# A change to a kernel

A Trainium2 kernel in raw Bass. Each change is traced through the code before it is run; then its result is given, and at the end why.

## The inputs

From the reference program:

~~~python
D_MODEL = 1024
BATCH = 1
SEQ = 512
DEPTH = 2
CTX_LEN = 256
GRID_W = 64
D_MIX = D_MODEL
W_ATTN = D_MIX // 4
W_FOURIER = D_MIX // 4
W_CONV = D_MIX // 4
W_POOL = D_MIX // 4
HEAD_DIM = 64
N_Q_HEADS = W_ATTN // HEAD_DIM
N_KV_HEADS = 2
Q_PER_KV = N_Q_HEADS // N_KV_HEADS
N_FOURIER_HEADS = 4
FOURIER_HEAD_DIM = W_FOURIER // N_FOURIER_HEADS
CONV_WIDTH = 31
POOL_WINDOWS = (2, 4, 8, 16)
POOL_GROUP = W_POOL // len(POOL_WINDOWS)
D_FF = -(-(8 * D_MODEL) // (3 * 256)) * 256
ROPE_THETA = 10000.0
Q_BLOCK = 128
EPS = 1e-6
ATTN_SCALE = HEAD_DIM ** -0.5
OFF_Q = 0
OFF_K = OFF_Q + N_Q_HEADS * HEAD_DIM
OFF_V = OFF_K + N_KV_HEADS * HEAD_DIM
OFF_F = OFF_V + N_KV_HEADS * HEAD_DIM
OFF_C = OFF_F + W_FOURIER
OFF_P = OFF_C + 2 * W_CONV
D_IN = OFF_P + W_POOL
RET_HEADS = 8
RET_DK = 64
RET_DV = 128
RET_CHUNK = 128
CONV_W = 1024
CONV_K = 3
MLA_HEADS = 8
MLA_NOPE = 128
MLA_ROPE = 64
MLA_DV = 128
Q_LORA = 384
KV_LORA = 256
ATTN_BLOCK = 128
ROPE_BASE = 10000.0
def setup_inputs(seed=0):
    out = dict(first_inputs(seed))
    for name, value in second_inputs(seed + 1).items():
        if name != "x":
            out[name + "_2"] = value
    return out
def setup_inputs(seed=0):
    import zlib
    import numpy as np
    out = dict(_drawn_inputs(seed))
    spreads = {}
    factors = {'g_norm1': 3.294,
     'q_norm_g': 8.0,
     'k_norm_g': 8.0,
     'conv_dw_b': 4.54,
     'conv_ln_g': 6.771,
     'conv_ln_b': 6.039,
     'pool_scale': 5.072,
     'post_norm_2': 3.716,
     'even_conv_b_2': 30.727,
     'ret_gn_2': 6.412,
     'q_a_norm_2': 8.0,
     'kv_a_norm_2': 4.925}
    for name, (base, spread) in spreads.items():
        noise = np.random.default_rng([zlib.crc32(name.encode()), seed]).standard_normal(out[name].shape)
        drawn = base * np.exp(spread * noise) if base else spread * noise
        out[name] = __import__('jax').numpy.asarray(drawn.astype(out[name].dtype))
    for name, factor in factors.items():
        out[name] = (out[name] * factor).astype(out[name].dtype)
    return out
~~~

## The kernel

This version passes the check below. Parts that the changes do not touch are left out, as marked.

~~~python
from contextlib import ExitStack
import numpy as np
import concourse.bass as bass
from concourse import mybir
F32 = mybir.dt.float32
F32R = mybir.dt.float32r
I32 = mybir.dt.int32
ALU = mybir.AluOpType
ACT = mybir.ActivationFunctionType
AX = mybir.AxisListType
P = 128
NX, NC = 512, 256
NT = NX + NC
DC = 8
FH = 11
EPS = 1e-6
RAW = 4
SBUF_END = 229312
# ... lines 19 to 26 left out
class Gemm:
    def __init__(self, name, kc, n, j0, at):
        self.name, self.kc, self.n, self.j0, self.at = name, kc, n, j0, at
def plan():
    gemms, used = [], {}
    j = 0
    for name, kc, n in (
        [x for l in range(2) for x in (
            (f"win{l}", 8, 13), (f"wout{l}", 8, 8),
# ... lines 36 to 42 stand in the diff
        j += n
    return gemms
GEMMS = plan()
GEMM = {g.name: g for g in GEMMS}
MOD_FIRST = 16
MOD_ALL = 40
MOD_STARTS = (0, MOD_FIRST, 40, 62, 70, 92)
JMOD = GEMM["wout0"].j0 + 2
# ... lines 51 to 57 left out
def _par_layout():
    at = 0
# ... lines 60 to 73 left out
def _con_layout():
    at = 0
# ... lines 76 to 81 left out
def wait(eng, sem, value):
    if isinstance(value, int) and value <= 0:
        return
    eng.wait_ge(sem, value)
def build_program(nc, d):
    stack = ExitStack()
    with stack:
        base = nc.sbuf_base
        top = [(base + 63) // 64 * 64]
        def at(name, shape, dt, offset):
            return nc.alloc_sbuf_tensor_at(name, [P, shape], dt, offset=offset)
# ... lines 93 to 97 left out
        X = Xf[:, :].rearrange("p (c t) -> p c t", c=DC)
        xhi_t, xlo_t = sb("operand_hi", DC * NT, F32R), sb("operand_lo", DC * NT, F32R)
        XH = xhi_t[:, :].rearrange("p (c t) -> p c t", c=DC)
        XL = xlo_t[:, :].rearrange("p (c t) -> p c t", c=DC)
# ... lines 102 to 106 left out
        cosT, sinT = sb("cosT", NX), sb("sinT", NX)
# ... lines 108 to 111 left out
        region = top[0]
        silu_c = at("silu_c", 2 * DC * P, F32, SBUF_END - 8 * DC * P)
        mod_half = [cosT, sinT]
        def pa(name):
            a, w = PAR[name]
            return par[:, a:a + w]
        def co(name):
            a, w = CON[name]
            return con[:, a:a + w]
# ... lines 121 to 136 left out
        wf = smallw[:, 0:512].rearrange("p (k m) -> p k m", k=2)
        wpw = smallw[:, 512:1024].rearrange("p (k m) -> p k m", k=2)
        wpl = smallw[:, 1024:1280].rearrange("p (k m) -> p k m", k=2)
        zone = top[0] = max(top[0], region + 24 * NX * 4)
        W = [sb(f"work{s}", NT) for s in range(8)]
# ... lines 142 to 148 stand in the diff
        HL = hlo_t[:, :].rearrange("p (c t) -> p c t", c=FH)
        fsilu, fh = sb("ffn_silu", NT), sb("ffn_h", NT)
        endB = top[0]
        phase()
        QK = sb("ret_qk", 8 * NX)[:, :].rearrange("p (c t) -> p c t", c=8)
        VE = sb("ret_v", 4 * 1024)[:, :].rearrange("p (b f) -> p b f", b=4)
        RT = sb("ret_r", 8 * NX)[:, :].rearrange("p (c t) -> p c t", c=8)
        MH = at("mix_hi", 8 * NX, F32R, region)[:, :].rearrange("p (c t) -> p c t", c=8)
        ML = at("mix_lo", 8 * NX, F32R, region + 8 * NX * 4)[:, :].rearrange("p (c t) -> p c t", c=8)
        Y = at("layer_y", 8 * NX, F32, region + 16 * NX * 4)[:, :].rearrange("p (c t) -> p c t", c=8)
        assert zone >= top[0]
        decay = [at(f"decay{s}", NX, F32, zone + s * NX * 4) for s in range(2)]
        scT = [at(f"scoresT{s}", 1280, F32, zone + (2 * NX + 1280 * s) * 4) for s in range(2)]
        ce_c, ce_u, ce_y, ce_s, ce_z = (at(n, NX + 2, F32, zone + i * 2112) for i, n in enumerate(("ce_c", "ce_u", "ce_y", "ce_s", "ce_z")))
# ... lines 163 to 166 left out
        VO = sb("v_lat", 4 * 1024)[:, :].rearrange("p (b f) -> p b f", b=4)
        SG = sb("silu_gate", 8 * NX)[:, :].rearrange("p (c t) -> p c t", c=8)
        QR = X[:, :, NX:NT]
        kr = sb("k_rope", NX)
# ... lines 171 to 182 stand in the diff
        M0, M1, MM = ps("misc0", 1024), ps("misc1", 512), ps("misc2", 512)
        def sem(name):
            return stack.enter_context(nc.semaphore(name))
        raw_landed = [sem(f"raw_landed{s}") for s in range(RAW)]
        hi_ready, lo_ready = sem("hi_ready"), sem("lo_ready")
        panel_done = sem("panel_done")
        bank_free = [sem("bank_free0"), sem("bank_free1")]
        mod_step, afac_ready, c_ready, c_landed = sem("mod_step"), sem("afac_ready"), sem("c_ready"), sem("c_landed")
        half_landed = [sem("half_landed0"), sem("half_landed1")]
        par_landed, x_landed, small_landed = sem("par_landed"), sem("x_landed"), sem("small_landed")
        rope_landed, out_landed = sem("rope_landed"), sem("out_landed")
        sq_ready, sq_used, sd_ready, rs_ready = sem("sq_ready"), sem("sq_used"), sem("sd_ready"), sem("rs_ready")
        square_ready, square_added = sem("square_ready"), sem("square_added")
        t_ready = sem("t_ready")
        operand_hi, operand_lo = sem("operand_hi"), sem("operand_lo")
# ... lines 198 to 204 stand in the diff
        probs_ready, probsT_ready, probsT_copied, pv_done = (
            sem("probs_ready"), sem("probsT_ready"), sem("probsT_copied"), sem("pv_done"))
        gated = sem("gated")
        ln_sum, ln_centered, ln_scaled, ln_act, pool_ready = (
            sem("ln_sum"), sem("ln_centered"), sem("ln_scaled"), sem("ln_act"), sem("pool_ready"))
        h_hi, h_lo = sem("h_hi"), sem("h_lo")
        decay_landed, ret_scores, ret_masked, ret_pv, ret_copied, ret_normed = (
            [sem("decay_landed0"), sem("decay_landed1")], sem("ret_scores"), sem("ret_masked"), sem("ret_pv"), sem("ret_copied"), sem("ret_normed"))
        ce_tick, trig = sem("ce_tick"), sem("trig")
        def where(g, i, u):
            jj = g.j0 + u
# ... lines 216 to 227 left out
        def freed(eng, j):
            wait(eng, bank_free[j % 2], j // 2 + 1)
# ... lines 230 to 253 left out
        def _(sp):
# ... lines 255 to 257 left out
            def mod_panel(k):
# ... lines 259 to 263 left out
                sp.dma_start(raw[r % RAW][:, 0:DC * P], d["wmod"][k]).then_inc(raw_landed[r % RAW], 16)
            def panels(name, first=0, stop=None):
                g = GEMM[name]
                def body(i, u):
# ... lines 268 to 277 left out
                    sp.dma_start(raw[slot][:, 0:g.kc * P], d[f"w{g.kc}"][g.at + 4 * i + u]).then_inc(raw_landed[slot], 16)
# ... lines 279 to 281 left out
            sp.dma_start(X[:, :, :], d["xt"]).then_inc(x_landed, 16)
# ... lines 283 to 293 left out
            for c in range(DC):
                sp.wait_ge(resid_ready, DC + c + 1)
                sp.dma_start(d["out"][:, c, :], X[:, c, 0:NX]).then_inc(out_landed, 16)
            sp.wait_ge(out_landed, 16 * DC)
# ... lines 298 to 308 left out
        def _(pe):
            n = dict(sq=0, inst=0, op=0, rope=0, unit=0, turn=0, added=0, direct=0, spread=0)
            xh, xl = (lambda k: XH[:, k, :]), (lambda k: XL[:, k, :])
            def big(name, xh, xl, width, ready=0, after=None, ready_sem=operand_lo):
                g = GEMM[name]
                def body(i, u):
                    j, b, used, _, _ = where(g, i, u)
                    p = 4 * i + u
                    pe.wait_ge(lo_ready, j + 1)
                    wait(pe, bank_free[b], used)
                    first = isinstance(p, int) and p == 0
                    tw = width(p) if callable(width) else width
                    segs = [s for s in SEGS if s[0] < tw]
                    for k in range(g.kc):
                        if first:
                            wait(pe, ready_sem, ready - g.kc + k + 1)
                        for q, (w, a) in enumerate(((whi, xh(k)), (whi, xl(k)), (wlo, xh(k)))):
                            for t0, tn in segs:
                                mm = pe.matmul(G[b][:, t0:t0 + tn], w[b][:, k * P:(k + 1) * P], a[:, t0:t0 + tn],
                                               start=(k == 0 and q == 0), stop=(k == g.kc - 1 and q == 2))
                    mm.then_inc(panel_done, 1)
                    if after is not None:
                        after(p)
                each_panel(pe, g, body)
            def sum_squares(nchunks, width, sq_tiles, by_head=False, total=None):
                h, nb = (2, width // P) if by_head else (1, width // P)
                sel = co("half") if by_head else ones[:, 0:1]
                wait(pe, sd_ready, n["inst"])
                if total is not None:
                    n["added"] += DC - 1
                    pe.wait_ge(square_added, n["added"])
                for c in range(nchunks):
                    if total is None:
                        n["direct"] += 1
                        pe.wait_ge(sq_ready, n["direct"])
                    square = sq_tiles[n["sq"] % 2] if total is None else total
                    for tb in range(nb):
                        mm = pe.matmul(MM[:, h * tb:h * tb + h], square[:, tb * P:(tb + 1) * P], sel,
                                       start=(c == 0 and tb == 0), stop=(c == nchunks - 1 and tb == nb - 1),
                                       skip_group_check=True)
                    mm.then_inc(sq_used, 1)
                    n["sq"] += 1
                n["inst"] += 1
            def spread_roots(width, sq_tiles, free=None):
                pe.wait_ge(rs_ready, n["spread"] + 1)
                if free is not None:
                    free()
                r = sq_tiles[2 + n["spread"] % 2]
                for tb in range(width // P):
                    mm = pe.transpose(M0[:, tb * P:(tb + 1) * P], r[:, tb * P:(tb + 1) * P], ident)
                mm.then_inc(rb_ready, 1)
                n["spread"] += 1
            def rms(nchunks, width, sq_tiles, by_head=False, free=None, total=None):
                sum_squares(nchunks, width, sq_tiles, by_head, total)
                spread_roots(width, sq_tiles, free)
# ... lines 364 to 378 left out
            def rotate(chunk, perm):
                wait(pe, rope_done, n["rope"])
                o = M1[:, 0:NX] if len(chunk.shape) == 2 else M1[:, 0:NX].rearrange("p (a t) -> p a t", a=2)
                pe.matmul(o, perm, chunk, start=True, stop=True).then_inc(rot_ready, 1)
                n["rope"] += 1
# ... lines 384 to 420 left out
            for l in range(2):
# ... lines 422 to 427 left out
                def qk_norm(p, l=l):
                    if 2 <= p - 3 <= 5:
                        sum_squares(1, win_width(l, p - 1), W, True)
                    if 2 <= p - 4 <= 5:
                        spread_roots(win_width(l, p - 2), W, lambda: wait(pe, qk_normed, 4 * l + p - 6))
# ... lines 433 to 444 left out
                nb = width // P
                fb = 6 * l
                for tb in range(nb):
                    wait(pe, ft_copied, fb + tb - 1)
                    for c in range(2):
                        mm = pe.matmul(M0[:, 512 * (tb % 2) + 256 * c:512 * (tb % 2) + 256 * c + 256],
                                       PR[:, c, tb * P:(tb + 1) * P], dftd, start=True, stop=True)
                    mm.then_inc(ft_ready, 1)
                freed(pe, g.j0 + g.n - 1)
# ... lines 454 to 466 stand in the diff
                for m in range(2):
                    small_product(l, lambda k, m: wf[:, k, m * P:(m + 1) * P], lambda k, s: PR[:, k, segs[s][0]:segs[s][0] + segs[s][1]],
                                  segs, 2, m)
                wait(pe, operand_lo, n["op"])
                pe.wait_ge(rope_done, n["rope"])
# ... lines 472 to 499 left out
                for half in range(2):
                    big(f"fin{l}{half}", xh, xl, width, ready=n["op"])
                    big(f"fout{l}{half}", lambda k: HH[:, k, :], lambda k: HL[:, k, :], width,
                        ready=FH * (2 * l + half + 1), ready_sem=h_lo)
# ... lines 504 to 506 left out
            def turn_value(name, j):
                freed(pe, j)
                turn((vfD if name == "ov" else vfE)[j % 2], NX // P, lambda: wait(pe, turn_copied, n["turn"] - 1))
# ... lines 510 to 516 left out
            pe.wait_ge(rope_done, n["rope"])
# ... lines 518 to 536 left out
            def head_norm(p):
                if 1 <= p <= 7:
                    spread_roots(NX, W, lambda: wait(pe, ret_normed, p))
                if p <= 6:
                    sum_squares(1, NX, W)
            sum_squares(1, NX, W)
            spread_roots(NX, W)
            sum_squares(1, NX, W)
            big("eg", xh, xl, NX, ready=n["op"], after=lambda p: head_norm(p + 1))
            n["op"] += 8
            big("eout0", lambda k: MH[:, k, :], lambda k: ML[:, k, :], NX, ready=n["op"])
            big("econv", xh, xl, NX, ready=n["op"])
            n["op"] += 8
            big("eout1", lambda k: MH[:, k, :], lambda k: ML[:, k, :], NX, ready=n["op"])
            rms(1, NX, W, total=W[1])
# ... lines 552 to 568 stand in the diff
            pe.wait_ge(rope_done, n["rope"])
            def score2(unit, o):
                h, q0, _, nk = unit
                part = slice(64 * (h % 2), 64 * (h % 2) + 64)
                yield pe.matmul(o[:, 0:nk], QN[:, h, q0:q0 + P], KN[:, h, 0:nk], start=True, stop=False)
                piece = QR[part, 2 * (h // 2) + q0 // 256, q0 % 256:q0 % 256 + P]
                yield pe.matmul(o[:, 0:nk], piece, kr[part, 0:nk], start=False, stop=True)
            attention(units2, score2, lambda h, kb: VO[:, kb, h * P:(h + 1) * P],
                      lambda h, q0: (M1, MM)[h % 2][:, q0:q0 + P], (dprobs, dprobsT), 2)
            big("oout", xh, xl, NX, ready=n["op"])
            rms(1, NX, WY, total=WY[1])
        @block.scalar
        def _(act):
            n = dict(sq=0, squared=0, added=0, inst=0, op=0, mp=0, t=0, unit=0, turn=0)
            eps = co("eps")
            def high(j_static, rnd):
# ... lines 585 to 588 left out
                nc.scalar.activation(whi[j_static % 2][:, 0:w], raw[j_static % RAW][:, 0:w], ACT.Copy).then_inc(hi_ready, 1)
            def stage(name, evac=None, after=None):
                g = GEMM[name]
                def body(i, u):
                    j, b, _, _, _ = where(g, i, u)
                    act.wait_ge(panel_done, j + 1)
                    if evac is not None:
                        evac(i, u, G[b], bank_free[b])
                    js = g.j0 + u + (4 * i if isinstance(i, int) else 4)
                    high(js + 2, (g.j0 + u + 2) // RAW + i + ring_shift(js + 2))
                    if after is not None:
                        after(i, u)
                each_panel(act, g, body)
            def rms(sources, width, Wt, ready):
                for c, src in enumerate(sources):
                    ready(c)
                    wait(act, sq_used, n["sq"] - 1)
                    nc.scalar.activation(Wt[n["sq"] % 2][:, 0:width], src, ACT.Square).then_inc(sq_ready, 1)
                    n["sq"] += 1
            def square(c, src, width, tile, total, ready):
# ... lines 609 to 611 left out
                nc.scalar.activation((total if c == 0 else tile)[:, 0:width], src, ACT.Square).then_inc(square_ready, 1)
                n["added"] += c > 0
                n["sq"] += c == DC - 1
            def root(width, dim, heads=1):
                act.wait_ge(sq_used, n["sq"])
                wait(act, rs_ready, n["inst"] - 1)
                k, a = heads * width // P, 12 * (n["inst"] % 2)
                nc.scalar.activation(rootT[:, a:a + k], MM[:, 0:k], ACT.Sqrt, bias=eps,
                                     scale=1.0 / dim).then_inc(sd_ready, 1)
                n["inst"] += 1
            def high_operand(dst, src, scale=None):
                if scale is None:
                    nc.scalar.activation(dst, src, ACT.Copy).then_inc(operand_hi, 1)
                else:
                    nc.scalar.activation(dst, src, ACT.Copy, scale=scale).then_inc(operand_hi, 1)
                n["op"] += 1
            def norm_mod(l, which, width):
                root(width, 1024)
                if l == 0 and which == 0:
                    high(0, ring_shift(0))
                    high(1, ring_shift(0))
                for c in range(DC):
                    act.wait_ge(t_ready, n["t"] + 1)
                    n["t"] += 1
                    for s, (t0, tn) in enumerate([s for s in SEGS if s[0] < width]):
                        m = 2 * ((24 if which else 0) + c) + s
                        ins = nc.scalar.activation(XH[:, c, t0:t0 + tn], W[4 + c % 4][:, t0:t0 + tn], ACT.Identity,
# ... lines 639 to 650 stand in the diff
                high_operand(dst[:, 0:width], src[:, 0:width], scale)
            def attention(units, scale, tiles, finish):
                ends = head_ends(units)
                base = n["unit"]
                def exps(i):
# ... lines 656 to 661 left out
                def copies(i):
# ... lines 663 to 665 left out
                    nc.scalar.activation(tiles[1][i % 2][:, 0:nk], M0[:, 0:nk], ACT.Copy).then_inc(probsT_copied, 1)
# ... lines 667 to 680 left out
            nc.scalar.activation(silu_c[:, :], silu_c[:, :], ACT.Silu).then_inc(c_ready, 1)
            act.wait_ge(par_landed, 32)
            act.wait_ge(x_landed, 16)
            for l in range(2):
# ... lines 685 to 689 left out
                act.dma_start(cosT[:, :], d["cosx"]).then_inc(rope_landed, 16)
                act.dma_start(sinT[:, :], d["sinx"]).then_inc(rope_landed, 16)
                act.dma_start(smallw[:, :], d["small"][l]).then_inc(small_landed, 16)
                def win_out(i, u, src, free, l=l, segs=segs):
# ... lines 694 to 708 left out
                    ins.then_inc(free, 1)
                def qk_norm(i, u, l=l):
                    p = 4 * i + u
                    if 5 <= p <= 8:
                        root(win_width(l, p - 1), 64, 2)
                    if 4 <= p <= 7:
                        tw = win_width(l, p)
                        rms([PR[:, p - 2, 0:tw]], tw, W, lambda _: freed(act, GEMM[f"win{l}"].j0 + p))
                    if p == 11:
                        n["turn"] += 1
                        act.wait_ge(turned, n["turn"])
                        nc.scalar.activation(vtok[:, 0:NT], M0[:, 0:NT], ACT.Copy).then_inc(turn_copied, 1)
# ... lines 721 to 738 stand in the diff
                for m in range(2):
                    mix_out(small_out(l, m), XH[:, 2 + m, :], width)
                def finish1(h, q0, qn):
                    part = slice(64 * (h % 2), 64 * (h % 2) + 64)
                    high_operand(XH[part, h // 2, q0:q0 + qn], M1[part, 0:qn])
                attention(units1(l), 0.125, (W[0:2], W[2:4]), finish1)
                act.wait_ge(ln_centered, l + 1)
                rms([acc[:, c, 0:width] for c in range(2)], width, W, lambda c: None)
                root(width, 256)
                for c in range(2):
                    act.wait_ge(ln_scaled, 2 * l + c + 1)
                    nc.scalar.activation(acc[:, c, 0:width], acc[:, c, 0:width], ACT.Silu, scale=pa(f"lng{l}")[:, c:c + 1],
                                         bias=pa(f"lnb{l}")[:, c:c + 1]).then_inc(ln_act, 1)
# ... lines 752 to 759 left out
                for half in range(2):
                    g = GEMM[f"fin{l}{half}"]
                    def silu(i, u, src, free, g=g):
                        if u % 2 == 0:
                            wait(act, bank_free[(g.j0 + u - 1) % 2], (g.j0 + u - 1) // 2 + 2 * i + 1)
                            nc.scalar.activation(fsilu[:, 0:width], src[:, 0:width], ACT.Silu).then_inc(free, 1)
                    def hidden(i, u, g=g):
                        if u % 2:
                            _, b, used, _, _ = where(g, i, u)
                            act.wait_ge(bank_free[b], used + 1)
                            nc.scalar.activation(HH[:, 2 * i + u // 2, 0:width], fh[:, 0:width], ACT.Copy).then_inc(h_hi, 1)
# ... lines 771 to 781 left out
                    stage(g.name, silu, hidden_and_mod)
                    def mod_and_square(i, u, half=half):
                        if l == 0:
                            mod_load(i, u, 22 + 30 * half, 4 if half else 8)
                        if half:
                            chunk_square(4 * i + u, GEMM[f"fout{l}1"], width, fsilu, fh)
# ... lines 788 to 798 stand in the diff
                def out(i, u, src, free):
                    nc.scalar.activation(tiles[(GEMM[name].j0 + u) % 2][:, 0:NX], src[:, 0:NX], ACT.Copy).then_inc(free, 1)
                def by_token(p):
                    act.wait_ge(turned, n["turn"] + 1)
                    nc.scalar.activation(dst[:, :, p * P:(p + 1) * P],
                                         M0[:, 512 * (n["turn"] % 2):512 * (n["turn"] % 2) + 512].rearrange("p (b f) -> p b f", b=4),
                                         ACT.Copy).then_inc(turn_copied, 1)
                    n["turn"] += 1
                stage(name, out, lambda i, u: by_token(4 * i + u - 1) if 4 * i + u else None)
                by_token(7)
            value_stage("ev", vfE, VE)
            for h in range(8):
                act.wait_ge(ret_pv, h + 1)
                nc.scalar.activation(RT[:, h, :], (M1, MM)[h % 2][:, 0:NX], ACT.Copy).then_inc(ret_copied, 1)
# ... lines 813 to 815 left out
            def head_square(h):
                rms([RT[:, h, :]], NX, W, lambda _: act.wait_ge(ret_copied, 8))
# ... lines 818 to 821 left out
            def eg_out(i, u, src, free):
                wait(act, t_ready, n["t"] - 1)
                nc.scalar.activation(W[4 + u % 2][:, 0:NX], src[:, 0:NX], ACT.Silu).then_inc(free, 1)
            def eg_high(i, u):
# ... lines 826 to 830 left out
                act.wait_ge(t_ready, n["t"] + 1)
# ... lines 832 to 836 left out
            def ce_out(i, u, src, free):
                if u == 3:
                    wait(act, t_ready, t0 + i)
                    nc.scalar.activation(ce_s[:, 0:NX], src[:, 0:NX], ACT.Silu).then_inc(free, 1)
            def ce_high(i, u):
                if u == 3:
                    act.wait_ge(t_ready, t0 + i + 1)
                    nc.scalar.activation(MH[:, i, :], ce_z[:, 0:NX], ACT.Copy).then_inc(operand_hi, 1)
            stage("econv", ce_out, ce_high)
            n["t"] += 8
            n["op"] += 8
            stage("eout1", None, lambda i, u: square(4 * i + u, Y[:, 4 * i + u, :], NX, W[0], W[1],
# ... lines 849 to 864 stand in the diff
                    nc.scalar.activation(QN[:, p, :], src[:, 0:NX], ACT.Copy).then_inc(free, 1)
                else:
                    nc.scalar.activation(QR[:, 2 * (p - 8):2 * (p - 8) + 2, :],
                                         src[:, 0:NX].rearrange("p (a t) -> p a t", a=2), ACT.Copy).then_inc(free, 1)
# ... lines 869 to 875 stand in the diff
                gates[0] += 1
                act.wait_ge(gated, gates[0])
                high_operand(XH[:, h, 0:NX], SG[:, h, :])
            attention(units2, 192.0 ** -0.5, (dprobs, dprobsT), finish2)
            stage("oout", None, lambda i, u: square(4 * i + u, Y2[:, 4 * i + u, :], NX, WY[0], WY[1],
                                                    lambda c: freed(act, GEMM["oout"].j0 + c)))
            root(NX, 1024)
        @block.vector
        def _(dve):
            n = dict(inst=0, op=0, t=0, step=0, rope=0, unit=0, squared=0, added=0, spread=0)
# ... lines 886 to 912 left out
            def low_operand(dst, src, hi, scale=None):
                dve.wait_ge(operand_hi, n["op"] + 1)
                if scale is None:
                    ins = nc.vector.tensor_tensor(dst, src, hi.bitcast(F32), ALU.subtract)
                else:
                    ins = nc.vector.scalar_tensor_tensor(dst, src, scale, hi.bitcast(F32), ALU.mult, ALU.subtract)
                ins.then_inc(operand_lo, 1)
                n["op"] += 1
            def norm_mod(l, which, width):
                r = invert(width, W)
                ws = [s for s in SEGS if s[0] < width]
                def low(c):
# ... lines 925 to 932 left out
                for c in range(DC):
                    if c >= 4:
                        dve.wait_ge(operand_lo, n["op"] - 1)
                    for s, (t0, tn) in enumerate(ws):
                        a = 16 * which + 8 * s + c
                        ins = nc.vector.scalar_tensor_tensor(W[4 + c % 4][:, t0:t0 + tn], X[:, c, t0:t0 + tn], afac[:, a:a + 1],
                                                             r[:, t0:t0 + tn], ALU.mult, ALU.mult)
                    ins.then_inc(t_ready, 1)
                    n["t"] += 1
# ... lines 942 to 948 stand in the diff
                    if c < k:
                        wait(dve, operand_lo, n["op"] - (1 if c < 2 else 0))
                        nc.vector.scalar_tensor_tensor(Wt[6 + c % 2][:, 0:NX], sources[c], gain[:, c:c + 1], r,
# ... lines 952 to 958 stand in the diff
                    t = Wt[4 + c % 2][:, 0:NX]
                    link(nc.vector.scalar_tensor_tensor(t, Yt[:, c, :], gain[:, c:c + 1], r, ALU.mult, ALU.mult))
                    nc.vector.tensor_tensor(X[:, c, 0:NX], X[:, c, 0:NX], t, ALU.add).then_inc(resid_ready, 1)
            def rope(chunk, tmp, three=False):
                view = (lambda a: a.rearrange("p (a t) -> p a t", a=2)) if three else (lambda a: a)
                dve.wait_ge(rot_ready, n["rope"] + 1)
                n["rope"] += 1
                link(nc.vector.tensor_tensor(view(tmp), view(M1[:, 0:NX]), view(sinT[:, :]), ALU.mult))
                link(nc.vector.tensor_tensor(chunk, chunk, view(cosT[:, :]), ALU.mult))
                nc.vector.tensor_tensor(chunk, chunk, view(tmp), ALU.add).then_inc(rope_done, 1)
# ... lines 969 to 987 left out
            def ring_mod(k):
                r = mod_ring(k)
                src = raw[r % RAW]
# ... lines 991 to 1059 left out
            for l in range(2):
# ... lines 1061 to 1166 left out
                for half in range(2):
                    g = GEMM[f"fin{l}{half}"]
                    def hidden(i, u, g=g, l=l, half=half):
# ... lines 1170 to 1176 left out
                        dve.wait_ge(bank_free[1 - b], (g.j0 + u - 1) // 2 + 2 * i + 1)
# ... lines 1178 to 1187 left out
                              (lambda p, half=half: half_mod(0, p, 22 + 30 * half, 4 if half else 8)) if l == 0 else None,
                              (width, fsilu, fh) if half else None)
                freed(dve, last(f"fout{l}1"))
                freed(dve, last(f"fout{l}1") - 1)
# ... lines 1192 to 1198 stand in the diff
            tau = (6.28125, 0.0019350051879882812, 3.019915981956753e-07)
            link(nc.vector.tensor_copy(ang, sinT[:, :].bitcast(I32)))
            link(nc.vector.tensor_scalar(ang, ang, co("inv"), None, ALU.mult))
            for s in range(2):
# ... lines 1203 to 1211 left out
                nc.vector.tensor_scalar(r, r, 3.1415925, -3.1415925, ALU.min, ALU.max).then_inc(trig, 1)
            dve.wait_ge(act_step, 2)
# ... lines 1214 to 1216 left out
            for h in range(8):
# ... lines 1218 to 1220 left out
                for jb, c0, cn in RET_AT:
                    src = G[h % 2][:, c0:c0 + cn] if c0 < 1024 else M0[:, 512 * (h % 2):512 * (h % 2) + cn]
# ... lines 1223 to 1230 left out
            for p in range(8):
# ... lines 1232 to 1237 left out
                nc.vector.tensor_tensor(W[6 + p % 2][:, 0:NX], W[4 + p % 2][:, 0:NX], RT[:, p, :], ALU.mult).then_inc(t_ready, 1)
# ... lines 1239 to 1248 left out
            def short_conv(i, u):
# ... lines 1250 to 1252 left out
                if u == 0:
                    dve.wait_ge(t_ready, t0 + i)
                    nc.vector.tensor_copy(ce_c[:, 0:NX], G[b][:, 0:NX]).then_inc(bank_free[b], 1)
                elif u == 1:
                    dve.wait_ge(bank_free[1 - b], (g.j0 + u - 1) // 2 + 2 * i + 1)
# ... lines 1258 to 1269 left out
                else:
                    dve.wait_ge(bank_free[1 - b], (g.j0 + u - 1) // 2 + 2 * i + 1)
                    dve.wait_ge(bank_free[b], used + 1)
                    dve.wait_ge(operand_lo, op0 + i)
                    nc.vector.tensor_tensor(ce_z[:, 0:NX], ce_c[:, 0:NX], ce_s[:, 0:NX], ALU.mult).then_inc(t_ready, 1)
# ... lines 1275 to 1279 left out
            g = GEMM["eout1"]
            freed(dve, last("eout0"))
            freed(dve, last("eout0") - 1)
            for p in range(8):
                j, b = g.j0 + p, (g.j0 + p) % 2
                dve.wait_ge(panel_done, j + 1)
                nc.vector.tensor_tensor(Y[:, p, :], G[b][:, 0:NX], Y[:, p, :], ALU.add).then_inc(bank_free[b], 1)
                add_square(p, NX, W[0], W[1])
            freed(dve, last("eout1"))
# ... lines 1289 to 1301 stand in the diff
                nc.vector.tensor_tensor(SG[:, h, :], o[:, 0:NX], SG[:, h, :], ALU.mult).then_inc(gated, 1)
                low_operand(XL[:, h, 0:NX], SG[:, h, :], XH[:, h, 0:NX])
            attention(units2, 192.0 ** -0.5, (dprobs, dprobsT), finish2, True)
            g = GEMM["oout"]
            for p in range(8):
                j, b = g.j0 + p, (g.j0 + p) % 2
# ... lines 1308 to 1310 left out
            freed(dve, last("oout"))
# ... lines 1312 to 1315 left out
def panel(w, cols):
    w = np.asarray(w)[:, cols]
    return w.reshape(-1, P, P).transpose(1, 0, 2).reshape(P, -1)
def panels(inp):
    by = {}
    def add(name, items):
        g = GEMM[name]
        assert len(items) == g.n, name
        by.setdefault(g.kc, []).extend(items)
    run = lambda a: np.arange(a, a + P)
    for l in range(2):
# ... lines 1327 to 1332 left out
        for half in range(2):
            add(f"fin{l}{half}", [panel(inp["w_ffn_in"][l], run(2 * FH * P * s + (FH * half + i) * P))
                                  for i in range(FH) for s in range(2)])
            add(f"fout{l}{half}", [panel(inp["w_ffn_out"][l][FH * P * half:FH * P * (half + 1)], run(P * m)) for m in range(8)])
    w = inp["even_w_in_2"][0]
    add("eqk", [panel(w, run(P * c)) for c in range(8)])
    add("ev", [panel(w, run(1024 + P * c)) for c in range(8)])
    add("eg", [panel(w, run(2048 + P * c)) for c in range(8)])
    add("eout0", [panel(inp["even_w_out_2"][0][0:1024], run(P * m)) for m in range(8)])
    add("econv", [panel(w, run(at + P * c)) for c in range(8) for at in (4096, 5120, 3072, 6144)])
# ... lines 1343 to 1349 stand in the diff
        + [panel(w, np.concatenate([r0 + 192 * 2 * c, r0 + 192 * (2 * c + 1)])) for c in range(4)])
    w = inp["w_kvb_2"][0]
    add("ok", [panel(w, run(256 * h)) for h in range(8)])
    add("ov", [panel(w, run(256 * h + P)) for h in range(8)])
    add("oout", [panel(inp["odd_w_out_2"][0], run(P * m)) for m in range(8)])
# ... lines 1355 to 1378 left out
def constants():
# ... lines 1380 to 1387 left out
    perm1, perm2 = np.zeros((P, P)), np.zeros((P, P))
# ... lines 1389 to 1429 left out
def kernel(**inputs):
# ... lines 1431 to 1437 left out
    for l in range(2):
        small[l, :, 0:512] = inp["w_fourier"][l].reshape(2, P, 256).transpose(1, 0, 2).reshape(P, 512)
        small[l, :, 512:1024] = inp["w_conv_pw"][l].reshape(2, P, 256).transpose(1, 0, 2).reshape(P, 512)
        for q in range(4):
            part, at = 64 * (q % 2), 1024 + P * (q // 2) + 64 * (q % 2)
# ... lines 1443 to 1461 left out
~~~

## The check

Each version is built for the chip and then run in the instruction-level simulator with its race detector on. The run must end, and the outputs must be finite and agree with the reference within bounds. A version can fail by a data race, a semaphore race, a deadlock, NaN or inf, wrong values, a read of memory that it has not written, or a refusal by the build. The simulator fills memory that was never written with NaN and refuses most reads of bytes that still belong to an earlier tile.

## Change 1, to the kernel above

~~~diff
--- before.py
+++ after.py
@@ -36,7 +36,7 @@
             (f"fin{l}0", 8, 2 * FH), (f"fout{l}0", FH, 8),
             (f"fin{l}1", 8, 2 * FH), (f"fout{l}1", FH, 8))]
         + [("eqk", 8, 8), ("ev", 8, 8), ("eg", 8, 8), ("eout0", 8, 8), ("econv", 8, 32), ("eout1", 8, 8),
-           ("oin", 8, 14), ("oq", 3, 12), ("ok", 2, 8), ("ov", 2, 8), ("oout", 8, 8)]
+           ("oin", 8, 6), ("ogate", 8, 8), ("oq", 3, 12), ("ok", 2, 8), ("ov", 2, 8), ("oout", 8, 8)]
     ):
         gemms.append(Gemm(name, kc, n, j, used.get(kc, 0)))
         used[kc] = used.get(kc, 0) + n
@@ -142,7 +142,7 @@
         endA = top[0]
         pB = at("pool_b", PP_W, F32, zone + 5120 * 4)
         ftok = at("fourier_tok", 6 * 512, F32, zone)
-        dft = [at(f"dft{s}", 1024, F32, zone + (3072 + 1024 * s) * 4) for s in range(2)]
+        dft = [at(f"dft{s}", 1024, F32, zone + (3072 + 1024 * s) * 4) for s in range(3)]
         phase()
         hhi_t, hlo_t = sb("hidden_hi", FH * NT, F32R), sb("hidden_lo", FH * NT, F32R)
         HH = hhi_t[:, :].rearrange("p (c t) -> p c t", c=FH)
@@ -171,12 +171,16 @@
         dprobs = [sb(f"dprobs{s}", NX) for s in range(2)]
         dprobsT = [sb(f"dprobsT{s}", NX) for s in range(2)]
         vfD = dprobs
+        LQH, LQL = (at(f"latent_q_{x}", 3 * NX, F32R, region + 16 * NX * 4 + x_at * 4)[:, :].rearrange("p (c t) -> p c t", c=3)
+                    for x, x_at in (("hi", 0), ("lo", 3 * NX)))
+        LKH, LKL = (at(f"latent_kv_{x}", 2 * NX, F32R, SBUF_END - 8 * DC * P + x_at * 4)[:, :].rearrange("p (c t) -> p c t", c=2)
+                    for x, x_at in (("hi", 0), ("lo", 2 * NX)))
         LAT = at("latent", 5 * NX, F32, region + 8 * NX * 4)[:, :].rearrange("p (c t) -> p c t", c=5)
         WL = [at(f"work_latent{s}", NX, F32, region + s * NX * 4) for s in range(8)]
         WY = [at(f"work_out{s}", NX, F32, region + (8 + s) * NX * 4) for s in range(8)]
         Y2 = at("layer_y2", 8 * NX, F32, region)[:, :].rearrange("p (c t) -> p c t", c=8)
         endD = top[0]
-        assert max(endA, endB) <= SBUF_END - 8 * DC * P and endD <= SBUF_END
+        assert max(endA, endB, endD) <= SBUF_END - 8 * DC * P
         def ps(name, width):
             return stack.enter_context(nc.psum_tensor(name, [P, width], F32))
         G = [ps("prod0", 1024), ps("prod1", 1024)]
@@ -198,7 +202,7 @@
         resid_ready = sem("resid_ready")
         conv_tick, dve_step, act_step = sem("conv_tick"), sem("dve_step"), sem("act_step")
         ft_ready, ft_copied, dft_landed, dft_used, fy_copied = (
-            sem("ft_ready"), sem("ft_copied"), [sem("dft_landed0"), sem("dft_landed1")], sem("dft_used"), sem("fy_copied"))
+            sem("ft_ready"), sem("ft_copied"), [sem("dft_landed0"), sem("dft_landed1"), sem("dft_landed2")], sem("dft_used"), sem("fy_copied"))
         mp_ready, rb_ready, turned, turn_copied = sem("mp_ready"), sem("rb_ready"), sem("turned"), sem("turn_copied")
         qk_normed, rot_ready, rope_done = sem("qk_normed"), sem("rot_ready"), sem("rope_done")
         scores_ready, negmax_ready, exp_done = sem("scores_ready"), sem("negmax_ready"), sem("exp_done")
@@ -454,13 +458,13 @@
                 freed(pe, g.j0 + g.n - 2)
                 for tb in range(nb):
                     pe.wait_ge(ft_copied, fb + tb + 1)
-                    pe.wait_ge(dft_landed[tb % 2], 16 * ((fb + tb) // 2 + 1))
+                    pe.wait_ge(dft_landed[tb % 3], 16 * (2 * l + tb // 3 + 1))
                     t0, tn = SEGS[tb // 4]
                     lastb = tb == 3 or tb == 5
                     for c in range(2):
                         for q in range(2):
                             mm = pe.matmul(G[c][:, t0:t0 + tn], ftok[:, tb * 512 + c * 256 + q * P:tb * 512 + c * 256 + (q + 1) * P],
-                                           dft[tb % 2][:, q * tn:(q + 1) * tn], start=(tb in (0, 4) and q == 0),
+                                           dft[tb % 3][:, q * tn:(q + 1) * tn], start=(tb in (0, 4) and q == 0),
                                            stop=(lastb and q == 1))
                     mm.then_inc(dft_used, 1)
                 pe.wait_ge(fy_copied, 2 * (l + 1))
@@ -552,17 +556,26 @@
             rms(DC, NX, W, free=lambda: pe.wait_ge(resid_ready, DC))
             n["op"] += DC
             big("oin", xh, xl, NX, ready=n["op"])
-            freed(pe, GEMM["oin"].j0 + 5)
-            rms(3, NX, WL)
-            rms(2, NX, WL, free=lambda: pe.wait_ge(t_ready, 8 * DC + 3))
+            def latent_norm(p):
+                if p in (0, 2):
+                    sum_squares(3 - p // 2, NX, WL)
+                elif p == 1:
+                    spread_roots(NX, WL)
+                elif p == 3:
+                    spread_roots(NX, WL, lambda: pe.wait_ge(t_ready, 8 * DC + 3))
+                elif p == 4:
+                    freed(pe, GEMM["oin"].j0 + 5)
+                    rotate(kr[:, 0:NX], co("perm2"))
+            big("ogate", xh, xl, NX, ready=n["op"], after=latent_norm)
             n["op"] += 5
-            rotate(kr[:, 0:NX], co("perm2"))
-            big("oq", xh, xl, NX, ready=n["op"] - 2)
-            for c in range(4):
-                freed(pe, GEMM["oq"].j0 + 8 + c)
-                rotate(QR[:, 2 * c:2 * c + 2, :], co("perm2"))
-            big("ok", lambda k: XH[:, 3 + k, :], lambda k: XL[:, 3 + k, :], NX, ready=n["op"])
-            big("ov", lambda k: XH[:, 3 + k, :], lambda k: XL[:, 3 + k, :], NX, ready=n["op"],
+            big("oq", lambda k: LQH[:, k, :], lambda k: LQL[:, k, :], NX, ready=n["op"] - 2)
+            kvh, kvl = (lambda k: LKH[:, k, :]), (lambda k: LKL[:, k, :])
+            def rotate_query(p):
+                if p % 2 == 0:
+                    freed(pe, GEMM["oq"].j0 + 8 + p // 2)
+                    rotate(QR[:, p:p + 2, :], co("perm2"))
+            big("ok", kvh, kvl, NX, ready=n["op"], after=rotate_query)
+            big("ov", kvh, kvl, NX, ready=n["op"],
                 after=lambda p: turn_value("ov", GEMM["ov"].j0 + p - 1) if p else None)
             turn_value("ov", last("ov"))
             pe.wait_ge(turn_copied, n["turn"])
@@ -639,12 +652,11 @@
                                                    bias=pa(f"mod{l}")[:, m:m + 1])
                     ins.then_inc(operand_hi, 1)
                     n["op"] += 1
-            def norm_plain(sources, dim, Wt, dst):
-                root(NX, dim)
-                for c in range(len(sources)):
+            def normed_high(dst, Wt):
+                for c in range(len(dst)):
                     act.wait_ge(t_ready, n["t"] + 1)
                     n["t"] += 1
-                    high_operand(XH[:, dst + c, 0:NX], Wt[6 + c % 2][:, 0:NX])
+                    high_operand(dst[c], Wt[6 + c % 2][:, 0:NX])
             def mix_out(src, dst, width, scale=None):
                 act.wait_ge(mp_ready, n["mp"] + 1)
                 n["mp"] += 1
@@ -721,18 +733,20 @@
                 stage(f"win{l}", win_out, qk_norm)
                 nb, fb = width // P, 6 * l
                 act.wait_ge(rope_done, 4 * (l + 1))
-                for tb in range(2):
-                    act.dma_start(dft[tb][:, 0:1024], d["dftx"][tb]).then_inc(dft_landed[tb % 2], 16)
+                def table_load(tb):
+                    if tb < 4:
+                        act.dma_start(dft[tb % 3][:, 0:1024], d["dftx"][tb]).then_inc(dft_landed[tb % 3], 16)
+                    else:
+                        act.dma_start(dft[tb % 3][:, 0:512], d["dftc"][tb - 4]).then_inc(dft_landed[tb % 3], 16)
+                for tb in range(3):
+                    table_load(tb)
                 for tb in range(nb):
                     act.wait_ge(ft_ready, fb + tb + 1)
                     nc.scalar.activation(ftok[:, tb * 512:(tb + 1) * 512], M0[:, 512 * (tb % 2):512 * (tb % 2) + 512],
                                          ACT.Copy).then_inc(ft_copied, 1)
-                for tb in range(2, nb):
-                    act.wait_ge(dft_used, fb + tb - 1)
-                    if tb < 4:
-                        act.dma_start(dft[tb % 2][:, 0:1024], d["dftx"][tb]).then_inc(dft_landed[tb % 2], 16)
-                    else:
-                        act.dma_start(dft[tb % 2][:, 0:512], d["dftc"][tb - 4]).then_inc(dft_landed[tb % 2], 16)
+                for tb in range(3, nb):
+                    act.wait_ge(dft_used, fb + tb - 2)
+                    table_load(tb)
                 act.wait_ge(dft_used, fb + nb)
                 for c in range(2):
                     nc.scalar.activation(PR[:, c, 0:width], G[c][:, 0:width], ACT.Copy).then_inc(fy_copied, 1)
@@ -788,11 +802,16 @@
                     stage(f"fout{l}{half}", None, mod_and_square)
             act.wait_ge(rope_done, 8)
             act.dma_start(sinT[:, :].bitcast(I32), d["pos"]).then_inc(rope_landed, 16)
-            norm_plain([X[:, c, 0:NX] for c in range(DC)], 1024, W, 0)
-            act.wait_ge(trig, 2)
-            nc.scalar.activation(sinT[:, :], W[0][:, 0:NX], ACT.Sin).then_inc(act_step, 1)
-            nc.scalar.activation(cosT[:, :], W[1][:, 0:NX], ACT.Sin).then_inc(act_step, 1)
-            stage("eqk", lambda i, u, src, free: nc.scalar.activation(QK[:, 4 * i + u, :], src[:, 0:NX], ACT.Copy).then_inc(free, 1))
+            root(NX, 1024)
+            normed_high([XH[:, c, 0:NX] for c in range(DC)], W)
+            def sines(i, u):
+                if 4 * i + u == 5:
+                    act.wait_ge(trig, 2)
+                    nc.scalar.activation(sinT[:, :], W[0][:, 0:NX], ACT.Sin).then_inc(act_step, 1)
+                    nc.scalar.activation(cosT[:, :], W[1][:, 0:NX], ACT.Sin).then_inc(act_step, 1)
+            stage("eqk", lambda i, u, src, free: nc.scalar.activation(QK[:, 4 * i + u, :], src[:, 0:NX], ACT.Copy).then_inc(free, 1),
+                  sines)
+            act.wait_ge(act_step, 2)
             for h in range(2):
                 act.dma_start(decay[h][:, :], d["decay"][h]).then_inc(decay_landed[h], 16)
             def value_stage(name, tiles, dst):
@@ -849,16 +868,25 @@
                                                      lambda c: freed(act, GEMM["eout1"].j0 + c)))
             root(NX, 1024)
             rms([X[:, c, 0:NX] for c in range(DC)], NX, W, lambda c: act.wait_ge(resid_ready, c + 1))
-            norm_plain([X[:, c, 0:NX] for c in range(DC)], 1024, W, 0)
+            root(NX, 1024)
+            normed_high([XH[:, c, 0:NX] for c in range(DC)], W)
             def oin_out(i, u, src, free):
                 p = 4 * i + u
-                dst = LAT[:, p, :] if p < 5 else kr[:, 0:NX] if p == 5 else SG[:, p - 6, :]
-                nc.scalar.activation(dst, src[:, 0:NX], ACT.Silu if p > 5 else ACT.Copy).then_inc(free, 1)
+                nc.scalar.activation(LAT[:, p, :] if p < 5 else kr[:, 0:NX], src[:, 0:NX], ACT.Copy).then_inc(free, 1)
             stage("oin", oin_out)
             rms([LAT[:, c, :] for c in range(3)], NX, WL, lambda c: None)
-            norm_plain([LAT[:, c, :] for c in range(3)], 384, WL, 0)
-            rms([LAT[:, c, :] for c in range(3, 5)], NX, WL, lambda c: None)
-            norm_plain([LAT[:, c, :] for c in range(3, 5)], 256, WL, 3)
+            def latent_norm(i, u):
+                p = 4 * i + u
+                if p == 0:
+                    root(NX, 384)
+                    rms([LAT[:, c, :] for c in range(3, 5)], NX, WL, lambda c: None)
+                elif p == 2:
+                    root(NX, 256)
+                    normed_high([LQH[:, c, :] for c in range(3)], WL)
+                elif p == 4:
+                    normed_high([LKH[:, c, :] for c in range(2)], WL)
+            stage("ogate", lambda i, u, src, free: nc.scalar.activation(SG[:, 4 * i + u, :], src[:, 0:NX], ACT.Silu).then_inc(free, 1),
+                  latent_norm)
             def oq_out(i, u, src, free):
                 p = 4 * i + u
                 if p < 8:
@@ -869,7 +897,6 @@
             act.wait_ge(operand_lo, n["op"])
             stage("oq", oq_out)
             stage("ok", lambda i, u, src, free: nc.scalar.activation(KN[:, 4 * i + u, :], src[:, 0:NX], ACT.Copy).then_inc(free, 1))
-            act.wait_ge(rope_done, 8 + 8 + 5)
             value_stage("ov", vfD, VO)
             gates = [0]
             def finish2(h, q0, qn):
@@ -942,7 +969,7 @@
                     if c:
                         low(c - 1)
                 low(DC - 1)
-            def norm_plain(sources, gain, Wt, dst):
+            def norm_plain(sources, gain, Wt, high, low):
                 r = invert(NX, Wt)
                 k = len(sources)
                 for c in range(k + 1):
@@ -952,7 +979,7 @@
                                                        ALU.mult, ALU.mult).then_inc(t_ready, 1)
                         n["t"] += 1
                     if c:
-                        low_operand(XL[:, dst + c - 1, 0:NX], Wt[6 + (c - 1) % 2][:, 0:NX], XH[:, dst + c - 1, 0:NX])
+                        low_operand(low[:, c - 1, 0:NX], Wt[6 + (c - 1) % 2][:, 0:NX], high[:, c - 1, 0:NX])
             def norm_post(Yt, gain, Wt):
                 r = invert(NX, Wt)
                 for c in range(DC):
@@ -1192,7 +1219,7 @@
                 if l == 0:
                     modulation(1, 0)
                     modulation(1, 1)
-            norm_plain([X[:, c, 0:NX] for c in range(DC)], pa("pre")[:, 0:8], W, 0)
+            norm_plain([X[:, c, 0:NX] for c in range(DC)], pa("pre")[:, 0:8], W, XH, XL)
             dve.wait_ge(rope_landed, 80)
             ang, k_, turns = W[4][:, 0:NX], W[5][:, 0:NX], W[6][:, 0:NX]
             magic = 1.5 * 2.0 ** 23
@@ -1289,13 +1316,13 @@
             freed(dve, last("eout1") - 1)
             norm_post(Y, pa("post")[:, 0:8], W)
             dve.wait_ge(resid_ready, 8)
-            norm_plain([X[:, c, 0:NX] for c in range(DC)], pa("pre")[:, 8:16], W, 0)
-            norm_plain([LAT[:, c, :] for c in range(3)], pa("qa"), WL, 0)
-            norm_plain([LAT[:, c, :] for c in range(3, 5)], pa("kva"), WL, 3)
-            rope(kr[:, 0:NX], dprobs[0][:, 0:NX])
+            norm_plain([X[:, c, 0:NX] for c in range(DC)], pa("pre")[:, 8:16], W, XH, XL)
+            norm_plain([LAT[:, c, :] for c in range(3)], pa("qa"), WL, LQH, LQL)
+            norm_plain([LAT[:, c, :] for c in range(3, 5)], pa("kva"), WL, LKH, LKL)
+            rope(kr[:, 0:NX], dprobsT[0][:, 0:NX])
             for c in range(4):
                 freed(dve, GEMM["oq"].j0 + 8 + c)
-                rope(QR[:, 2 * c:2 * c + 2, :], dprobs[0][:, 0:NX], True)
+                rope(QR[:, 2 * c:2 * c + 2, :], dprobsT[0][:, 0:NX], True)
             def finish2(unit, h, q0, qn):
                 o = (M1, MM)[h % 2]
                 dve.wait_ge(pv_done, unit)
@@ -1343,7 +1370,8 @@
     add("eout1", [panel(inp["even_w_out_2"][0][1024:2048], run(P * m)) for m in range(8)])
     w = inp["odd_w_in_2"][0]
     r0 = np.arange(640, 704)
-    add("oin", [panel(w, c) for c in [run(P * c) for c in range(5)] + [np.concatenate([r0, r0])] + [run(704 + P * c) for c in range(8)]])
+    add("oin", [panel(w, c) for c in [run(P * c) for c in range(5)] + [np.concatenate([r0, r0])]])
+    add("ogate", [panel(w, run(704 + P * c)) for c in range(8)])
     w = inp["w_qb_2"][0]
     r0 = np.arange(128, 192)
     add("oq", [panel(w, run(192 * h)) for h in range(8)]
~~~

### Trace

1. The diff in order.
- GEMM table: `oin` 14 becomes `oin` 6 plus `ogate` 8.
- SBUF: third table `dft[2]`; new `LQH/LQL` at region+16·NX·4 and `LKH/LKL` at SBUF_END−8192; stricter assert on `endD`.
- Semaphores: a third `dft_landed`.
- PE Fourier: slots and counts modulo 3.
- PE latent part: `latent_norm` in `ogate`, query rotations in `ok`, operands from the new tiles.
- ACT: `normed_high`; three table loads up front; the sines moved to panel 5 of `eqk`; latent norms in `ogate`; the `rope_done` 21 wait removed.
- DVE: `norm_plain` takes its destinations; the rope scratch becomes `dprobsT[0]`.
- Host: panel lists split the same way.

2. Numbering. One layer has 13+8+22+8+22+8 = 81 panels, so `eqk` starts at 162, `ev` 170, `eg` 178, `eout0` 186, `econv` 194, `eout1` 226, `oin` 234, `ogate` 240, `oq` 248. `oq` had 234+14 = 248 before. The kc=8 index advances by 6 then 8, and the host adds 5+1 and then 8 panels with the same columns. The sync order (lines 283 to 293) is left out, as are the `lo_ready` producer and `each_panel`. The printed numbering closes.

3. Table counts. In layer 0, blocks 0..5 use slots 0,1,2,0,1,2, two loads each. PE waits 16 for tb 0..2 and 32 for tb 3..5. In layer 1, `16 * (2*l + tb//3 + 1)` starts at 48, one load past 32. With nb=4 it ends at tb=3, slot 0, 64. Reload tb=3 waits `dft_used` fb+1, tb=5 waits fb+3; each is the slot's previous reader. Layer 1's first loads follow `act.wait_ge(dft_used, fb + nb)`. Counts and slot reuse close.

4. Table bytes. In floats from `zone`: `ftok` 0..3072, `dft[0]` 3072..4096, `dft[1]` 4096..5120, `dft[2]` 5120..6144. W is 8·768 = 6144 floats when it begins at `zone`, so the new table ends with W. But `pB = at("pool_b", PP_W, F32, zone + 5120 * 4)` begins at exactly float 5120. Before, the second table ended where `pB` starts; now `dft[2]` and `pB` share their start.

5. Are pool accesses to `pB` ordered against the table? ACT waits `rope_done` 4(l+1), then `for tb in range(3): table_load(tb)` starts the write to `dft[2]` at once. That wait covers DVE's own work only up to the last rotation. PE holds `dft[2]` as an operand until tb=2 (and tb=5 in layer 0). The Fourier hunk adds no wait for a pool result before the load and no `dft_used` wait before the pool starts. The vector body of the layer (1061 to 1166) is left out, so the pool's position is not visible. The layout bears on it: attention takes W[0:4], which is 0..3072, so a `pB` live only with attention had no need to begin after both tables. A start at 3072+2·1024 is what a buffer sharing its lifetime with two tables needs. If the pool runs beside the Fourier product, its `pB` writes and the DMA are unordered. The Trainium skill's architecture overview says engines run in parallel and only a semaphore orders them. This stays open as the main suspicion.

6. Sines in `eqk`. At p=5 ACT waits `trig` 2. DVE produces it after the norm from W and `sinT`, without PE. `high(js+2)` precedes the callback, so panels up to 169 have their high parts. DVE waits `act_step` 2 before reusing W[1] as `scT`; ACT waits it before the decay DMA over W[0] and W[1]. PE's rotations of QK (lines 510 to 516) are left out; they would block only if placed inside `eqk`. The printed lines close.

7. `ogate` interleave, p=0. ACT's third LAT square waits for the first to be used. PE reaches `sum_squares(3)` after panel 240, whose high part came at the end of `oin` and whose bank 0 was freed by 238. ACT p=0 evacuates, issues high 242, takes root 384 and writes two squares; the second needs only earlier squares used. p=1: PE waits `rs_ready`, which DVE gives after that root. No circle.

8. p=2: PE sums two chunks after `sd_ready`, so MM has been read. ACT root 256 precedes `normed_high` for three LQ chunks. DVE's third product waits for a low, which waits for ACT's high; both advance. p=3: PE transposes after the second invert and `t_ready` 67, so M0 is no longer read. p=4: PE's panel needs bank 0 (evacuated at ACT p=2) and high 244 (issued at p=2). PE then rotates `kr`; ACT consumes the LK products, whose `rb_ready` came at p=3. Panel 247 needs high 247 from ACT p=5, after those products. The order ends.

9. New operands. F32R tiles are written by ACT, then by DVE, before PE's `operand_lo` waits n−2 and n. `LQH/LQL` span 16..22 NX of `region`, formerly Y; `norm_post(Y)` ends before `oin`. `LKH/LKL` take 4096 bytes each, filling exactly the 8192 bytes of `silu_c`, last needed by the layer-1 modulation. Lines 163 to 166 are left out. If QN and KN fill the first 16 NX there, `VO` lands on LQ, but it is written in `ov`, after `oq` has read LQ. `endD`'s exact sum cannot be formed; `endA` already includes W.

10. Removed `rope_done` 21 wait. It protected `dprobs`, used as `vfD` in `ov`. Rope scratch is now `dprobsT[0]`. PE still has `pe.wait_ge(rope_done, n["rope"])` before scores, and ACT's copies into `dprobsT` follow PE transposes. M1 rotations in `ok` wait `rope_done` one by one; `ov` turns use M0. ACT's `operand_lo` wait before `oq` keeps QN off live WL. Closed.

11. Weighing. The latent overlap holds up on counts, tiles and order. The only collision without a closing line is `dft[2]` with `pB` at float 5120, loaded immediately after `rope_done`. Whether the pool is concurrent is inferred from the layout, not printed, so some chance of passing remains. The forecast is an unordered access there, met in layer 0, before any output could show wrong values.

Verdict before the run: it fails with a data race (chance of passing: 38 in 100).

### Result

The version passed the check.

## Why change 1 passed

A near version failed with a data race:

~~~text
RaceCondition: Single-core race (core 0)
WRITE(decay0_99) without proper synchronization with prior op READ(work0_76) which is Activation instruction #674, but this WRITE is only synchronized with Activation instructions through #673. The current op is SDMA packets on HWDGE queue of Activation (qActDynamicHW) engines 0,1,2,3,4,5,6,7,8,9,10,11,12,13,14,15 (#129 on engine 0).
Prior Instruction I-12113 : ACT Activation wait:S[trig]>=2 out=[dt.float32@sinT_63_set:[[512, 128], [1, 512]]] in=[dt.float32@work0_76_set:[[768, 128], [1, 512]], 0, 1, 0] func=ActivationFunctionType.Sin  update:S[act_step]++1
[cut]
~~~

From that version to this one:

~~~diff
--- before.py
+++ after.py
@@ -812,4 +812,5 @@
             stage("eqk", lambda i, u, src, free: nc.scalar.activation(QK[:, 4 * i + u, :], src[:, 0:NX], ACT.Copy).then_inc(free, 1),
                   sines)
+            act.wait_ge(act_step, 2)
             for h in range(2):
                 act.dma_start(decay[h][:, :], d["decay"][h]).then_inc(decay_landed[h], 16)
~~~

The easiest break is the move of the two `ACT.Sin` reads of `W[0]` and `W[1]` into panel 5 of `eqk`. After that stage the Activation queue starts the `decay[h]` loads. From `zone`, `decay[0]` fills floats 0..512, inside `W[0]`; `decay[1]` fills 512..1024, reaching `W[1]`, which begins at 768.

The near version lacks `act.wait_ge(act_step, 2)` there. Its message pairs the write of `decay0_99` with the Sin read of `work0_76`, Activation #674, synchronised only through #673. Being earlier in the ACT program does not order a read before a DMA issued later; a completion wait does. That rule comes from the message, and the Trainium skill's PSUM page agrees: a sequencer waits for dispatch, not completion.

Stage waits fall short. ACT's last `panel_done` wait is for panel 169, whose bank was freed by the evacuation of 167 and whose high part was issued, both before the sines. #673 is likely that high part.

In the earlier kernel the sines preceded `eqk`. Evacuation of 162 followed them, freed bank 0 for panel 164, and ACT waited for that panel. ACT's strict FIFO made this enough. Each Sin increments `act_step`, as it did before, and the new ACT wait for 2 covers both reads before either load.

On a chip. No chip run of this version is shown, and a pass in the simulator leaves that open.

The trace in hindsight. Step 5 went wrong, and step 11 turned it into the verdict. Step 4's overlap is real: `dft[2]` and `pB` both start at float 5120. But step 5 inferred from the offset `zone + 5120 * 4` that `pB` is live together with the tables. An address shows where a buffer lies, not when it is used. The pool's accesses are in vector lines left out, so the printed code could neither prove nor exclude the race. The simulator reported none; which wait orders the pair is not printed. The open point deserved less weight than a majority forecast.

The printed code did show the risk that the near version met. Step 6 visited it and closed it correctly with the `act_step` wait, yet step 11 did not name it as the riskiest place. Step 6 also did not test whether the stage's own waits already covered the sines; they do not.

The recounted table loads, panel numbers, `t_ready` 67 and tile sizes hold. Step 9's remark on `VO` stays conditional on lines left out.

To carry over. When reads on an engine move later into a pipelined stage, check whether a completion wait after their new position still precedes a DMA from that engine's queue that overwrites the tiles. Shared addresses alone do not show shared lifetimes.
